# A change to a kernel

A Trainium2 kernel in raw Bass. Each change is traced through the code before it is run; then its result is given, and at the end why.

## The inputs

From the reference program:

~~~python
D_MODEL = 1024
BATCH = 1
SEQ = 256
DEPTH = 2
DEC_BATCH = 1
DEC_SEQ = 64
PAST_LEN = 256
CHUNK = 64
MLA_HEADS = 8
Q_RANK = 256
KV_RANK = 256
NOPE_DIM = 64
ROPE_DIM = 32
V_DIM = 64
ROPE_THETA = 10000.0
Q_BLOCK = 128
ATTN_SCALE = (NOPE_DIM + ROPE_DIM) ** -0.5
MLSTM_HEADS = 4
MLSTM_DH = 128
MLSTM_WIDTH = MLSTM_HEADS * MLSTM_DH
GMLP_GROUPS = 4
GMLP_DG = 128
GMLP_WIDTH = GMLP_GROUPS * GMLP_DG
GMLP_CHUNK = 128
BRANCH_WIDTH = 512
N_BRANCH = 3
N_EXPERTS = 16
N_GROUPS = 4
EXPERTS_PER_GROUP = N_EXPERTS // N_GROUPS
TOP_K = 2
D_EXPERT = 256
D_SHARED = 256
DN_ALPHA = (2 * DEPTH) ** 0.25
DN_BETA = (8 * DEPTH) ** -0.25
EPS = 1e-5
IN_SIZES = (Q_RANK, KV_RANK, ROPE_DIM, MLSTM_WIDTH, MLSTM_WIDTH, MLSTM_WIDTH,
            MLSTM_HEADS, MLSTM_HEADS, MLSTM_WIDTH, GMLP_WIDTH, GMLP_WIDTH, N_BRANCH * D_MODEL)
D_IN = sum(IN_SIZES)
FGATE_OFF = sum(IN_SIZES[:7])
kernel_name = 'streaming_hybrid_mla_mlstm_gmlp_moe'
~~~

The reference program's inputs, by name, type and shape:

~~~text
x_prompt: float32 [1, 256, 1024]
x_sample: float32 [1, 64, 1024]
cache_mla_ckv: float32 [2, 1, 256, 256]
cache_mla_krope: float32 [2, 1, 256, 32]
state_mlstm_c: float32 [2, 1, 4, 128, 128]
state_mlstm_n: float32 [2, 1, 4, 128]
state_mlstm_m: float32 [2, 1, 4]
w_in: float32 [2, 1024, 6696]
b_in: float32 [2, 6696]
q_norm_g: float32 [2, 256]
kv_norm_g: float32 [2, 256]
w_uq: float32 [2, 256, 768]
w_ukv: float32 [2, 256, 1024]
gmlp_ln_g: float32 [2, 512]
gmlp_ln_b: float32 [2, 512]
gmlp_ws: float32 [2, 4, 128, 128]
gmlp_bs: float32 [2, 4, 128]
w_branch: float32 [2, 3, 512, 1024]
w_out: float32 [2, 1024, 1024]
ln1_g: float32 [2, 1024]
ln1_b: float32 [2, 1024]
router_w: float32 [1024, 16]
router_b: float32 [16]
moe_w_gate: float32 [2, 16, 1024, 256]
moe_w_up: float32 [2, 16, 1024, 256]
moe_w_down: float32 [2, 16, 256, 1024]
shared_w_gate: float32 [2, 1024, 256]
shared_w_up: float32 [2, 1024, 256]
shared_w_down: float32 [2, 256, 1024]
ln2_g: float32 [2, 1024]
ln2_b: float32 [2, 1024]
~~~

## The kernel

This version passes the check below. Parts that the changes do not touch are left out, as marked.

~~~python
from contextlib import ExitStack
import concourse.bass as bass
import numpy as np
from concourse import mybir
F32, F16 = mybir.dt.float32, mybir.dt.float16
ALU = mybir.AluOpType
ACT = mybir.ActivationFunctionType
AXX = mybir.AxisListType.X
P = 128
DM, L = 1024, 2
TP, TS, PAST = 256, 64, 256
T = TP + TS
KD = DM // P
HEADS, NOPE, ROPE, VD, RANK = 8, 64, 32, 64, 256
MH, DH, CH = 4, 128, 64
NCH = T // CH
GW = 512
EXPERTS, GROUPS, PER_GROUP, DE = 16, 4, 4, 256
ALPHA = (2 * L) ** 0.25
EPS = 1e-5
ATT_SCALE = (NOPE + ROPE) ** -0.5
KSCALE = DH ** -0.5
NEG = -1e30
MROW = NOPE + ROPE
KATT = MROW + 2
KEYS = PAST + T
KH = KEYS // 2
WS = 64.0
XS = 4.0
UN = 1.0 / (WS * XS)
GS = 1024.0
CAP = P
H0 = 2 * T
SLOTS = 4
LEAD = 3
RAW = 8
BLK = 8 * P
FRONT = 9
# ... lines 39 to 41 left out
O0 = B0 + 12
# ... lines 43 to 45 left out
NB = D1 + EXPERTS + 1
assert D1 + EXPERTS + 1 == NB
def slot(l, n):
    return (l * NB + n) % SLOTS
C_FRONT, C_MLSTM, C_GATE = 0, 6, 22
C_QG, C_KVG, C_L1G, C_L1B, C_L2G, C_L2B, NPAR = 46, 48, 50, 58, 66, 74, 82
TILES = [(0, P), (P, P), (2 * P, TS)]
class Signal:
    def __init__(self, ctx, nc, name, per, before=0):
        self.sem, self.per, self.before = ctx.enter_context(nc.semaphore(name)), per, before
    def value(self, layer, n):
        return layer * self.per + (n + self.before)
def build_trunk(nc, d):
    with ExitStack() as ctx:
        def sb(name, shape, dt=F32):
            return ctx.enter_context(nc.sbuf_tensor(name, shape, dt))
        def sig(name, per, before=0):
            return Signal(ctx, nc, name, per, before)
        w32 = sb("w32", [P, RAW, BLK])
        whi = sb("whi", [P, SLOTS, BLK], F16)
        wlo = sb("wlo", [P, SLOTS, BLK], F16)
# ... lines 67 to 69 left out
        acc = sb("acc", [P, KD * T])
# ... lines 71 to 80 left out
        HEND = H0 + 2 * EXPERTS * CAP
# ... lines 82 to 94 left out
        mhi = arena_b[:, 0:4 * T].bitcast(F16).rearrange("p (n t) -> p n t", t=T)
        mlo = arena_b[:, 4 * T:8 * T].bitcast(F16).rearrange("p (n t) -> p n t", t=T)
# ... lines 97 to 186 left out
        bank = [ctx.enter_context(nc.psum_tensor(f"bank{i}", [P, 512], F32)) for i in range(8)]
# ... lines 188 to 198 left out
        blk_done = sig("blk_done", NB)
# ... lines 200 to 202 left out
        z_ev = sig("z_ev", 53)
# ... lines 204 to 252 left out
        m_used = sig("m_used", 24, 4)
        m_hi = sig("m_hi", KD)
        m_lo = sig("m_lo", KD)
        acc_pre = sig("acc_pre", 2)
        y_done = sig("y_done", 2 * KD)
        y_sq = sig("y_sq", 2 * KD)
        y_sum = sig("y_sum", 2)
# ... lines 260 to 271 left out
        g_tr = sig("g_tr", 1)
        g_hi = sig("g_hi", 1)
        g_lo = sig("g_lo", 1)
        gm_set = sig("gm_set", 1)
        pos_ps = sig("pos_ps", 1)
        oh_set = sig("oh_set", 1)
        most_set = sig("most_set", 1)
        xt_ps = sig("xt_ps", 12)
        xt_ev = sig("xt_ev", 12)
        gt_h = sig("gt_h", 1)
        gt_l = sig("gt_l", 1)
        xg_ps = sig("xg_ps", 20)
        xg_ev = sig("xg_ev", 20)
        ot_ps = sig("ot_ps", GROUPS)
        ot_ev = sig("ot_ev", GROUPS, 1)
        yg_hi = sig("yg_hi", 2 * GROUPS)
        yg_lo = sig("yg_lo", 2 * GROUPS, 2)
        e_tanh = sig("e_tanh", EXPERTS)
        e_free = sig("e_free", EXPERTS, 2)
        e_prod = sig("e_prod", EXPERTS, 2)
        e_hi = sig("e_hi", EXPERTS)
        e_lo = sig("e_lo", EXPERTS)
        sums = sig("sums", 8)
        gb_ps = sig("gb_ps", EXPERTS)
        u_tanh = sig("u_tanh", 2 * (EXPERTS + 1))
        u_free = sig("u_free", 2 * (EXPERTS + 1))
        u_prod = sig("u_prod", 2 * (EXPERTS + 1))
        u_hi = sig("u_hi", 2 * (EXPERTS + 1))
        u_lo = sig("u_lo", 2 * (EXPERTS + 1))
        N_CONST = 13
        block = ctx.enter_context(nc.Block())
        @block.sync
        def _(sp):
            H = KD // 2 * T
            sp.dma_start(xT[:, 0:H], d["x"][:, 0:H]).then_inc(x_in.sem, 16)
            sp.dma_start(xT[:, H:KD * T], d["x"][:, H:KD * T]).then_inc(x_in2.sem, 16)
            def load(n):
                sp.dma_start(w32[:, n % RAW, :], d["w"][n * P:(n + 1) * P, :]
                             ).then_inc(loaded[n % RAW].sem, 16)
            for n in range(SLOTS):
                load(n)
                if n == 0:
                    sp.dma_start(par[:, :], d["par"]).then_inc(par_in.sem, 16)
            for dst, name in ((ident[:, :], "ident"), (mmask[:, :], "mmask"),
                              (scan_keep[:, :], "scan_keep"), (mats16[:, :, :], "mats16"),
                              (slot_no[:, :], "slot_no"),
                              (m_init[:, :], "m_init"),
                              (cosT[:, :], "cos"), (sinT[:, :], "sin"),
                              (rw[:, :, :], "rw"), (exp_sel[:, :], "exp_sel"),
                              (rank4[:, :, :], "rank4"), (rank16[:, :, :], "rank16")):
                sp.dma_start(dst, d[name]).then_inc(consts_in.sem, 16)
            sp.dma_start(rb[:, :, :].rearrange("p a e -> p (a e)"),
                         d["rb"].partition_broadcast(P)).then_inc(consts_in.sem, 16)
            def front_out(l):
                sp.wait_ge(c_hi.sem, c_hi.value(l, 3))
                sp.dma_start(d["ckv"][bass.ds(l * P, P), :],
                             kv_out[:, :, :].rearrange("p k t -> p (k t)")).then_inc(stored.sem, 16)
                sp.wait_ge(kr_done.sem, kr_done.value(l, 1))
                sp.dma_start(d["kr_out"][bass.ds(l * ROPE, ROPE), :], kr[:, PAST:KEYS]
                             ).then_inc(stored.sem, 16)
                sp.wait_ge(r_arg.sem, r_arg.value(l, 1))
                sp.dma_start(d["m_out"][bass.ds(l * MH, MH), :], m_at[:, :]).then_inc(stored.sem, 16)
            def key_rows(l):
                sp.wait_ge(c_lo.sem, c_lo.value(l, 3))
                sp.dma_start(k_att[NOPE:MROW, :, :], kr.unsqueeze(1).broadcast_to([ROPE, 4, KEYS])
                             ).then_inc(att_rows.sem, 16)
                sp.dma_start(k_att[MROW:KATT, :, :],
                             d["att_mask"][:, T:T + KEYS].unsqueeze(1).broadcast_to([2, 4, KEYS])
                             ).then_inc(att_rows.sem, 16)
            def query_rows(l):
                sp.wait_ge(num_ps.sem, num_ps.value(l, MH))
                sp.dma_start(q_att[MROW:KATT, :, :],
                             d["att_mask"][:, 0:T].unsqueeze(1).broadcast_to([2, 4, T])
                             ).then_inc(att_rows.sem, 16)
# ... lines 346 to 362 left out
            for n in range(SLOTS, L * NB):
                if n >= RAW:
                    sp.wait_ge(lo_done.sem, n - RAW + 1)
                load(n)
                if n % NB == U0 and n < NB * (L - 1):
                    layer_load(n // NB + 1)
                if n % NB == M0 + RAW + 2:
# ... lines 370 to 380 left out
        def _(pool):
            nc.gpsimd.memset(ones[:, :], 1.0).then_inc(consts_set.sem, 1)
            nc.gpsimd.memset(ones_dm[:, :], 1.0 / DM).then_inc(consts_set.sem, 1)
            nc.gpsimd.memset(eps_col[:, :], EPS).then_inc(consts_set.sem, 1)
            nc.gpsimd.memset(m_at[:, :], 0.0).then_inc(consts_set.sem, 1)
            nc.gpsimd.memset(stat[:, :, :], 1.0).then_inc(consts_set.sem, 1)
            nc.gpsimd.memset(gm16[:, :, :], 0.0).then_inc(consts_set.sem, 1)
            for first in (num_ps, att_done, dc_ps, h_done, g_done, s_ps, sp_ps, o_lo, t_sb, stored,
                          m_used, yg_lo, e_free, e_prod, ot_ev):
                pool.sem_inc(first.sem, first.before)
        N_SET = 6
        @block.scalar
        def _(act):
            A = nc.scalar.activation
            def hi_at(l, n):
                n += l * NB
                if n < L * NB:
                    act.wait_ge(loaded[n % RAW].sem, 16 * (n // RAW + 1))
                    if n >= SLOTS:
                        act.wait_ge(blk_done.sem, n + 1 - SLOTS)
                    A(whi[:, n % SLOTS, :], w32[:, n % RAW, :], ACT.Copy, scale=WS
                      ).then_inc(hi_done.sem, 1)
# ... lines 403 to 417 left out
            def square(l, k, c):
                act.wait_ge(y_done.sem, y_done.value(l, KD * k + c + 1))
                if c >= 4:
                    act.wait_ge(sq_sum.sem, sq_sum.value(l, (KD - 1) * k + max(1, c - 4)))
                A(ysq[:, c % 4, :], acc[:, c * T:(c + 1) * T], ACT.Square).then_inc(y_sq.sem, 1)
            act.wait_ge(x_in.sem, 16)
            for c in range(KD):
# ... lines 425 to 431 left out
            for l in range(0, L):
                def hi_lead(g):
                    hi_at(l, g + LEAD)
# ... lines 435 to 517 left out
                for h in range(0, MH):
                    g0 = h * MPER + M0
                    def evac(step, dst, func, par_t, col, scale=UN):
                        act.wait_ge(blk_done.sem, blk_done.value(l, g0 + (step + 1)))
                        A(dst, bank[(M0 + step) % 4][:, 0:T], func, scale=scale,
                          bias=par_t[:, bass.ds(col, 1)]).then_inc(z_ev.sem, 1)
                    def hi_m(step):
                        hi_at(l, g0 + (step + LEAD))
# ... lines 526 to 567 left out
                    def hi_a(step):
                        hi_at(l, g0 + (step + LEAD))
# ... lines 570 to 584 left out
                    def gate_tanh(j):
                        act.wait_ge(blk_done.sem, blk_done.value(l, g0 + (3 + j)))
                        A(gates[:, bass.ds((hf * 6 + (12 + j)) * T, T)],
                          bank[j % 4][:, 0:T], ACT.Tanh, scale=UN / 2,
                          bias=par_h[:, bass.ds(hf * 6 + (C_GATE + 12 + j), 1)]).then_inc(z_ev.sem, 1)
# ... lines 590 to 616 left out
                    def out_hi(p):
                        act.wait_ge(o_ps.sem, o_ps.value(l, hf * 6 + (3 * p + 3)))
                        A(br_hi[:, bass.ds((hf * 2 + p) * T, T)], bank[7][:, 0:T], ACT.Copy,
                          scale=XS).then_inc(o_hi.sem, 1)
# ... lines 621 to 635 left out
                for c in range(KD):
                    act.wait_ge(m_used.sem, m_used.value(l, 17 + c))
                    A(mhi[:, c, :], acc[:, c * T:(c + 1) * T], ACT.Copy, scale=UN * XS / 2
                      ).then_inc(m_hi.sem, 1)
                act.wait_ge(m_lo.sem, m_lo.value(l, KD))
                if l:
                    act.wait_ge(x_res.sem, x_res.value(l - 1, 1))
                A(acc[:, :], xT[:, :], ACT.Copy, scale=ALPHA).then_inc(acc_pre.sem, 1)
                act.wait_ge(stored.sem, stored.value(l, 16 * (4 + 2 * MH)))
                A(rw_hi[:, :, :], rw[:, :, :], ACT.Copy, scale=WS).then_inc(rw_h.sem, 1)
# ... lines 646 to 650 left out
                UPB = [(U0 + j) % 4 for j in range(4)]
                UE = 2 * (EXPERTS + 1)
                def x_tokens(j):
                    for n in range(3 * j, 3 * j + 3):
                        act.wait_ge(xt_ps.sem, xt_ps.value(l, n + 1))
                        A(x_tok[:, n * 512:(n + 1) * 512], bank[4 + n % 3][:, :], ACT.Copy
                          ).then_inc(xt_ev.sem, 1)
# ... lines 658 to 663 left out
                def shared_tanh(f):
                    act.wait_ge(blk_done.sem, blk_done.value(l, U0 + 2 * f + 1))
                    A(ht[:, :], bank[UPB[2 * f]][:, 0:T], ACT.Tanh, scale=UN / 2).then_inc(u_tanh.sem, 1)
                def shared_hi(f):
                    act.wait_ge(u_prod.sem, u_prod.value(l, f + 1))
                    A(hhi[:, f * T:(f + 1) * T], h2[:, :], ACT.Copy, scale=UN * UN * XS / 2
                      ).then_inc(u_hi.sem, 1)
# ... lines 671 to 679 left out
                def gates_hi():
                    act.wait_ge(g_sel.sem, g_sel.value(l, 1))
                    A(gt_hi[:, :, :], rt[:, 7], ACT.Copy, scale=GS).then_inc(gt_h.sem, 1)
                act.wait_ge(most_set.sem, most_set.value(l, 1))
                def expert_hi(e, W, h0):
                    g0 = e * 4 + (U0 + 4)
                    for f in range(2):
# ... lines 687 to 694 left out
                        A(hhi[:, bass.ds((e * 2 + f) * W + h0, W)], h2[:, 0:W], ACT.Copy,
                          scale=UN * UN * XS / (2 * GS)).then_inc(u_hi.sem, 1)
                fits = act.value_load(most_i[0:1, 0:1]) < CAP + 1
                with act.If(fits):
# ... lines 699 to 711 left out
                    for gg in range(0, GROUPS // 2):
                        for g2 in range(2):
                            act.wait_ge(ot_ps.sem, ot_ps.value(l, gg * 2 + (g2 + 1)))
                            A(slot_tok[:, bass.ds((gg * 2 + g2) * T, T)], bank[7][:, 0:T], ACT.Copy,
                              scale=1 / (UN * XS)).then_inc(ot_ev.sem, 1)
                            for qq in range(0, 2):
                                for e2 in range(2):
                                    e = gg * 8 + qq * 2 + (4 * g2 + e2)
                                    g0 = e * 4 + (U0 + 4)
                                    def hi_e(j):
                                        hi_at(l, g0 + (j + LEAD))
# ... lines 723 to 726 left out
                                    A(ht[:, 0:2 * CAP], bank[UPB[2 * e2]][:, 0:2 * CAP], ACT.Tanh,
                                      scale=UN / 2).then_inc(e_tanh.sem, 1)
                                    hi_e(3)
                                    act.wait_ge(xg_ps.sem, xg_ps.value(l, e + 5))
# ... lines 731 to 735 left out
                                    A(hhi[:, bass.ds(e * (2 * CAP) + H0, 2 * CAP)], h2[:, 0:2 * CAP],
                                      ACT.Copy, scale=UN * UN * XS / (2 * GS)).then_inc(e_hi.sem, 1)
                    def group_out(g, g2, hf):
                        act.wait_ge(blk_done.sem, blk_done.value(l, g * 4 + ((D0, D1)[hf] + 5)))
                        A(y_hi[:, bass.ds(g * 512, 512)], bank[(4, 2)[hf] + g2][:, :], ACT.Copy,
                          scale=UN * XS).then_inc(yg_hi.sem, 1)
                    for gg in range(0, GROUPS // 2):
                        for g2 in range(2):
# ... lines 744 to 794 left out
        def _(dve):
            V = nc.vector
            def lo_at(l, n):
                n += l * NB
                if n < L * NB:
                    dve.wait_ge(hi_done.sem, n + 1)
                    V.scalar_tensor_tensor(wlo[:, n % SLOTS, :], w32[:, n % RAW, :], WS,
                                           whi[:, n % SLOTS, :], ALU.mult, ALU.subtract
                                           ).then_inc(lo_done.sem, 1)
            def ln_vector(l, k, gain, bias):
                last = l == L - 1 and k == 1
                par_g = par_c if last else par_x
                dve.wait_ge(ln_musq.sem, ln_musq.value(l, k + 1))
                V.tensor_tensor(var[:, 0, :], bank[5 + 2 * k][:, 0:T], mu[:, 1, :], ALU.subtract)
                dve.drain()
                V.tensor_scalar(var[:, 0, :], var[:, 0, :], 0.0, None, ALU.max).then_inc(ln_var.sem, 1)
                V.tensor_copy(mu[:, 0, :], bank[4 + 2 * k][:, 0:T])
                dve.drain()
                def centred(c):
                    V.tensor_tensor(acc[:, c * T:(c + 1) * T], acc[:, c * T:(c + 1) * T], mu[:, 0, :],
                                    ALU.subtract)
                def scaled(c):
                    V.scalar_tensor_tensor(xT[:, c * T:(c + 1) * T], acc[:, c * T:(c + 1) * T],
                                           par_g[:, gain + c:gain + c + 1], ln_r[:, :], ALU.mult, ALU.mult
                                           ).then_inc(ln_t.sem, 1)
                def split(c):
                    dve.wait_ge(x_hi.sem, x_hi.value(l, KD * k + c + 1))
                    V.scalar_tensor_tensor(xlo[:, c, :], xT[:, c * T:(c + 1) * T],
                                           par_x[:, bias + c:bias + c + 1], xhi[:, c, :],
                                           ALU.add, ALU.subtract).then_inc(x_split.sem, 1)
                for c in range(5):
                    centred(c)
                dve.drain()
                dve.wait_ge(ln_std.sem, ln_std.value(l, k + 1))
                scaled(0)
                scaled(1)
                for c in range(2, 5):
                    scaled(c)
                    centred(c + 3)
                dve.drain()
                for c in range(5, KD):
                    scaled(c)
                if not last:
                    for c in range(KD):
                        split(c)
            def residual(l, k, c, b):
                V.scalar_tensor_tensor(acc[:, c * T:(c + 1) * T], bank[b][:, 0:T], UN,
                                       acc[:, c * T:(c + 1) * T], ALU.mult, ALU.add
                                       ).then_inc(y_done.sem, 1)
                if c:
                    dve.drain()
                    a = V.tensor_tensor(var[:, 0, :], acc[:, 0:T] if c == 1 else var[:, 0, :],
                                        acc[:, c * T:(c + 1) * T], ALU.add)
                if c == KD - 1:
                    a.then_inc(y_sum.sem, 1)
                if c > 1:
                    add_square(l, k, c - 1)
                if c == KD - 1:
                    add_square(l, k, c)
            def add_square(l, k, c):
                dve.wait_ge(y_sq.sem, y_sq.value(l, KD * k + c + 1))
                dve.drain()
                V.tensor_tensor(var[:, 1, :], ysq[:, 0, :] if c == 1 else var[:, 1, :], ysq[:, c % 4, :],
                                ALU.add).then_inc(sq_sum.sem, 1)
            for c in range(KD):
                dve.wait_ge(x_hi.sem, c + 1)
                V.scalar_tensor_tensor(xlo[:, c, :], xT[:, c * T:(c + 1) * T], XS, xhi[:, c, :],
                                       ALU.mult, ALU.subtract).then_inc(x_split.sem, 1)
            for n in range(LEAD + 1):
                lo_at(0, n)
            dve.wait_ge(consts_set.sem, N_SET)
            for l in range(0, L):
                def lo_lead(g):
                    n = g + LEAD
                    lo_at(l, n)
                lo_lead(1)
                dve.wait_ge(z_ev.sem, z_ev.value(l, 1))
# ... lines 872 to 898 left out
                for c in range(NCH):
                    s = c if c < 4 else 5
                    e = (c + 1) * CH - 1
                    dve.drain()
# ... lines 903 to 912 left out
                def chunks(ap):
                    return ap.rearrange("p (c t) -> p c t", t=CH)
                V.tensor_tensor(chunks(r_x[:, 1, 0:TP]), chunks(r_x[:, 0, 0:TP]), m_p, ALU.add)
                V.tensor_scalar(r_x[:, 1, TP:T], r_x[:, 0, TP:T], m_at[:, 5:6], None, ALU.add)
# ... lines 917 to 927 left out
                def tok_out(b, dst2, dst1, row, last):
                    V.scalar_tensor_tensor(dst2, bank[b][:, 0:2 * P].rearrange("p (i n) -> p i n", i=2),
                                           UN, row.unsqueeze(1).broadcast_to([P, 2, P]), ALU.mult,
                                           ALU.add)
                    V.scalar_tensor_tensor(dst1, bank[b][0:TS, 2 * P:3 * P], UN, row[0:TS, :],
                                           ALU.mult, ALU.add).then_inc(last.sem, 1)
                for i in range(4):
# ... lines 935 to 973 left out
                    def lo_m(step):
                        lo_at(l, g0 + (step + LEAD))
# ... lines 976 to 1007 left out
                    def decay(c):
                        return mrow_i[:, bass.ds(h * T + (c * CH + CH - 1), 1)]
# ... lines 1010 to 1080 left out
                for hf in range(0, 2):
                    g0 = hf * APER + A0
                    def lo_a(step):
                        lo_at(l, g0 + (step + LEAD))
                    dve.wait_ge(s_ps.sem, s_ps.value(l, hf * 6))
                    dve.wait_ge(blk_done.sem, blk_done.value(l, g0 + 1))
                    V.scalar_tensor_tensor(qr_t[:, 0, :], bank[6][:, 0:T], UN, cosT[:, :], ALU.mult,
                                           ALU.mult)
                    V.scalar_tensor_tensor(qr_t[:, 1, :], bank[7][:, 0:T], UN, sinT[:, :], ALU.mult,
                                           ALU.mult)
                    dve.drain()
# ... lines 1092 to 1099 left out
                    for j in range(2):
                        V.tensor_scalar(v_kv[:, 2 * j:2 * j + 2, :], bank[4 + j][:, :].rearrange(
                            "p (i n) -> p i n", i=2), UN, None, ALU.mult)
                    V.tensor_scalar(v_kv[0:TS, 4, :], bank[6][0:TS, 0:2 * P], UN, None, ALU.mult
                                    ).then_inc(v_ev.sem, 1)
                    def out_lo(p):
                        dve.wait_ge(o_hi.sem, o_hi.value(l, hf * 2 + (p + 1)))
                        V.scalar_tensor_tensor(br_lo[:, bass.ds((hf * 2 + p) * T, T)],
                                               bank[7][:, 0:T], XS,
                                               br_hi[:, bass.ds((hf * 2 + p) * T, T)], ALU.mult,
                                               ALU.subtract).then_inc(o_lo.sem, 1)
                    for j in range(6):
# ... lines 1112 to 1116 left out
                        dve.wait_ge(s_ps.sem, s_ps.value(l, u + 1))
                        w = 2 if j % 3 < 2 else 1
                        if w == 2:
                            V.tensor_reduce(sm[:, 0:1], b[:, 0:P], AXX, ALU.max)
                            V.tensor_reduce(sm[:, 1:2], b[:, P:3 * P], AXX, ALU.max)
                        else:
                            V.tensor_reduce(sm[:, 0:1], b[:, 0:T], AXX, ALU.max)
                        dve.drain()
# ... lines 1125 to 1129 left out
                        if w == 2:
                            V.tensor_scalar(prob[:, j % 2, 0:P], prob[:, j % 2, 0:P], sm[:, 6:7], None,
                                            ALU.mult)
                            V.tensor_scalar(prob[:, j % 2, P:3 * P], prob[:, j % 2, P:3 * P],
                                            sm[:, 7:8], None, ALU.mult).then_inc(p_norm.sem, 1)
                        else:
                            V.tensor_scalar(prob[:, j % 2, 0:T], prob[:, j % 2, 0:T], sm[:, 6:7], None,
                                            ALU.mult).then_inc(p_norm.sem, 1)
                    out_lo(1)
                for k in range(0, 3):
                    for j in range(4):
                        lo_at(l, k * 4 + (B0 + j + LEAD))
                        dve.wait_ge(blk_done.sem, blk_done.value(l, k * 4 + (B0 + j + 1)))
                        dve.wait_ge(z_ev.sem, z_ev.value(l, 53))
                        for i in range(2):
                            c = 2 * j + i
                            if k == 0:
                                V.scalar_tensor_tensor(acc[:, c * T:(c + 1) * T],
                                                       gates[:, bass.ds(c * T, T)], 1.0,
                                                       bank[c % 4][:, 0:T], ALU.add, ALU.mult
                                                       ).then_inc(m_used.sem, 1)
                                continue
                            V.scalar_tensor_tensor(mtmp[c % 2][:, :],
                                                   gates[:, bass.ds((k * 8 + c) * T, T)], 1.0,
                                                   bank[c % 4][:, 0:T], ALU.add, ALU.mult)
                            dve.drain()
                            V.tensor_tensor(acc[:, c * T:(c + 1) * T], acc[:, c * T:(c + 1) * T],
                                            mtmp[c % 2][:, :], ALU.add).then_inc(m_used.sem, 1)
                for c in range(KD):
                    dve.wait_ge(m_hi.sem, m_hi.value(l, c + 1))
                    V.scalar_tensor_tensor(mlo[:, c, :], acc[:, c * T:(c + 1) * T], UN * XS / 2,
                                           mhi[:, c, :], ALU.mult, ALU.subtract).then_inc(m_lo.sem, 1)
                V.memset(gate_hi, 0.0)
                V.memset(gate_lo, 0.0)
                V.memset(one_hot[:, GROUPS * 3 * CAP:], 0.0)
                dve.wait_ge(rw_h.sem, rw_h.value(l, 1))
                V.scalar_tensor_tensor(rw_lo[:, :, :], rw[:, :, :], WS, rw_hi[:, :, :], ALU.mult,
                                       ALU.subtract).then_inc(rw_l.sem, 1)
                for c in range(KD):
                    lo_lead(O0 + c)
                    dve.wait_ge(acc_pre.sem, acc_pre.value(l, 1))
                    dve.wait_ge(blk_done.sem, blk_done.value(l, O0 + c + 1))
                    residual(l, 0, c, (O0 + c) % 4)
                lo_lead(U0)
                ln_vector(l, 0, C_L1G, C_L1B)
                UPB = [(U0 + j) % 4 for j in range(4)]
                UE = 2 * (EXPERTS + 1)
                dve.wait_ge(r_e.sem, r_e.value(l, 1))
                S, SB, SM, EQ, KY, O1, O2 = range(1, 8)
                V.tensor_scalar(rt[:, S], rt[:, 0], 1.0, None, ALU.add)
                dve.drain()
                V.reciprocal(rt[:, S], rt[:, S])
                dve.drain()
                V.tensor_tensor(rt[:, SB], rt[:, S], rb[:, :, :], ALU.add)
                dve.drain()
                v4 = rt[:, SB].rearrange("p i (g q) -> p (i g) q", q=PER_GROUP)
                for n, (a, b) in enumerate(((0, 1), (0, 2), (0, 3), (1, 2), (1, 3), (2, 3))):
                    V.tensor_tensor(rp[:, :, n:n + 1], v4[:, :, a:a + 1], v4[:, :, b:b + 1], ALU.add)
                dve.drain()
                def g3(n):
                    return rg[:, n]
                V.tensor_reduce(g3(0).rearrange("p i g -> p (i g)"), rp[:, :, :], AXX, ALU.max)
                dve.drain()
                V.tensor_reduce(rg[:, 1, :, 0:1], g3(0), AXX, ALU.max)
                dve.drain()
                V.tensor_tensor(g3(2), g3(0), rg[:, 1, :, 0:1].broadcast_to([P, 3, GROUPS]), ALU.is_equal)
                dve.drain()
                V.tensor_tensor(g3(3), g3(2), rank4[:, :, :], ALU.mult)
                dve.drain()
                V.tensor_reduce(rg[:, 1, :, 1:2], g3(3), AXX, ALU.max)
                dve.drain()
                V.tensor_tensor(g3(4), g3(3), rg[:, 1, :, 1:2].broadcast_to([P, 3, GROUPS]), ALU.is_equal)
                dve.drain()
# ... lines 1203 to 1250 left out
                def hidden(n, ready1, f, W, c0, gate):
# ... lines 1252 to 1258 left out
                    dve.drain()
                    if gate is not None:
                        dve.wait_ge(gb_ps.sem, gb_ps.value(l, gate))
                        V.tensor_tensor(h2[:, 0:W], h1[:, 0:W], bank[4][:, 0:W], ALU.mult
                                        ).then_inc(u_prod.sem, 1)
                    else:
                        V.tensor_copy(h2[:, 0:W], h1[:, 0:W]).then_inc(u_prod.sem, 1)
                    dve.wait_ge(u_hi.sem, u_hi.value(l, n + 1))
                    scale = UN * UN * XS / (2 if gate is None else 2 * GS)
                    V.scalar_tensor_tensor(hlo[:, bass.ds(c0, W)], h2[:, 0:W], scale,
                                           hhi[:, bass.ds(c0, W)], ALU.mult, ALU.subtract
                                           ).then_inc(u_lo.sem, 1)
                dve.wait_ge(most_set.sem, most_set.value(l, 1))
                lo_lead(U0 + 2)
                dve.wait_ge(gt_h.sem, gt_h.value(l, 1))
                V.scalar_tensor_tensor(gt_lo[:, :, :], rt[:, 7], GS, gt_hi[:, :, :], ALU.mult,
                                       ALU.subtract).then_inc(gt_l.sem, 1)
                lo_lead(U0 + 3)
                def shared_lo():
                    for f in range(2):
                        hidden(f, U0 + (2 * f + 2), f, T, f * T, None)
                def expert_lo(e, W):
                    g0 = e * 4 + (U0 + 4)
                    for f in range(2):
                        lo_at(l, g0 + (2 * f + LEAD))
                        lo_at(l, g0 + (2 * f + 1 + LEAD))
                        hidden(e * 2 + (2 + f), g0 + (2 * f + 2), f, W, (e * 2 + f) * W + H0, e + 1)
                def half_out(hf):
                    dve.wait_ge(acc_pre.sem, acc_pre.value(l, 2))
                    for c in range(4):
                        dve.wait_ge(sums.sem, sums.value(l, 4 * hf + c + 1))
                        residual(l, 1, 4 * hf + c, ((0, 1, 2, 3), (4, 5, 0, 1))[hf][c])
                fits = dve.value_load(most_i[0:1, 0:1]) < CAP + 1
                with dve.If(fits):
                    shared_lo()
                    dve.wait_ge(g_hi.sem, g_hi.value(l, 1))
                    V.tensor_tensor(gate_lo[0:EXPERTS, :], bank[4][0:EXPERTS, :], gate_hi[0:EXPERTS, :],
                                    ALU.subtract).then_inc(g_lo.sem, 1)
                    lo_lead(U0 + 4)
                    W2 = 2 * CAP
                    def two(ap):
                        return ap.rearrange("p (f n) -> p f n", f=2)
                    for ee in range(0, EXPERTS // 2):
                        for e2 in range(2):
                            e = ee * 2 + e2
                            g0 = e * 4 + (U0 + 4)
                            def lo_e(j):
                                lo_at(l, g0 + (j + LEAD))
                            lo_e(1)
                            lo_e(2)
                            lo_e(3)
                            dve.wait_ge(e_tanh.sem, e_tanh.value(l, e + 1))
                            V.scalar_tensor_tensor(h1[:, 0:W2], ht[:, 0:W2], 1.0,
                                                   bank[UPB[2 * e2]][:, 0:W2], ALU.add, ALU.mult)
                            dve.drain()
                            dve.wait_ge(blk_done.sem, blk_done.value(l, g0 + 4))
                            V.tensor_tensor(h1[:, 0:W2], h1[:, 0:W2], bank[UPB[2 * e2 + 1]][:, 0:W2],
                                            ALU.mult).then_inc(e_free.sem, 1)
                            dve.drain()
                            dve.wait_ge(gb_ps.sem, gb_ps.value(l, e + 1))
                            V.tensor_tensor(two(h2[:, 0:W2]), two(h1[:, 0:W2]),
                                            bank[4 + 2 * e2][:, 0:CAP].unsqueeze(1).broadcast_to(
# ... lines 1321 to 1323 left out
                            V.scalar_tensor_tensor(hlo[:, bass.ds(e * W2 + H0, W2)], h2[:, 0:W2],
                                                   UN * UN * XS / (2 * GS),
                                                   hhi[:, bass.ds(e * W2 + H0, W2)], ALU.mult,
                                                   ALU.subtract).then_inc(e_lo.sem, 1)
                    def group_out(g, g2, hf):
                        dve.wait_ge(yg_hi.sem, yg_hi.value(l, g + (4 * hf + 1)))
                        V.scalar_tensor_tensor(y_lo[:, bass.ds(g * 512, 512)],
                                               bank[(4, 2)[hf] + g2][:, :], UN * XS,
                                               y_hi[:, bass.ds(g * 512, 512)], ALU.mult, ALU.subtract
                                               ).then_inc(yg_lo.sem, 1)
# ... lines 1334 to 1377 left out
        def _(pe):
            M = nc.tensor.matmul
            TR = nc.tensor.transpose
            def group(out, subs, s, rhs):
                n = 0
                for k, sub in enumerate(subs):
                    for w, part in ((whi, 0), (whi, 1), (wlo, 0)):
                        ins = M(out, w[:, s, sub * P:(sub + 1) * P], rhs(part, k), start=(n == 0),
                                stop=(n == 3 * len(subs) - 1))
                        n += 1
                return ins
            def x_rhs(part, k):
                return (xlo if part else xhi)[:, k, :]
            def ready(l, n):
                pe.wait_ge(lo_done.sem, lo_done.value(l, n + 1))
            def z_block(l, n, s, b):
                ready(l, n)
                group(bank[b][:, 0:T], range(8), s, x_rhs).then_inc(blk_done.sem, 1)
            def tok_block(l, n, s, b):
                ready(l, n)
                for i, (t0, m) in enumerate(TILES):
                    j = 0
                    for k in range(KD):
                        for x, w in ((xhi, whi), (xhi, wlo), (xlo, whi)):
                            ins = M(bank[b][0:m, i * P:(i + 1) * P], x[:, k, t0:t0 + m],
                                    w[:, s, k * P:(k + 1) * P], start=(j == 0), stop=(j == 3 * KD - 1))
                            j += 1
                ins.then_inc(blk_done.sem, 1)
            def stats(l, k):
                pe.wait_ge(y_sum.sem, y_sum.value(l, k + 1))
                M(bank[4 + 2 * k][:, 0:T], ones_dm[:, :], var[:, 0, :], start=True, stop=True)
                pe.wait_ge(sq_sum.sem, sq_sum.value(l, (k + 1) * (KD - 1)))
                M(bank[5 + 2 * k][:, 0:T], ones_dm[:, :], var[:, 1, :], start=True, stop=True
                  ).then_inc(ln_ps.sem, 1)
            def hi_passes(places, k):
                for b, s in places:
                    for w in (whi, wlo):
                        M(bank[b][:, 0:T], w[:, s, k * P:(k + 1) * P], xhi[:, k, :],
                          start=(k == 0 and w is whi), stop=False)
            def lo_passes(b, s, ready_x=None):
                for k in range(KD):
                    if ready_x is not None:
                        pe.wait_ge(x_split.sem, ready_x(k))
                    a = M(bank[b][:, 0:T], whi[:, s, k * P:(k + 1) * P], xlo[:, k, :], start=False,
                          stop=(k == KD - 1))
                a.then_inc(blk_done.sem, 1)
            pe.wait_ge(consts_set.sem, N_SET)
            for l in range(0, L):
                def z_wait(n):
                    pe.wait_ge(z_ev.sem, z_ev.value(l, n))
# ... lines 1428 to 1465 left out
                    def zb(step, freed_z, freed_v=None):
                        pe.wait_ge(z_ev.sem, z_ev.value(l, h * 7 + freed_z - 1))
                        if freed_v is not None:
                            pe.wait_ge(tokv.sem, tokv.value(l, freed_v))
                        return (l, g0 + step, slot(l, g0 + step), (M0 + step) % 4)
# ... lines 1471 to 1523 left out
                for hf in range(0, 2):
# ... lines 1525 to 1534 left out
                    a.then_inc(blk_done.sem, 1)
                    ready(l, g0 + 1)
                    pe.wait_ge(z_ev.sem, z_ev.value(l, hf * 10 + 33))
                    pe.wait_ge(t_sb.sem, t_sb.value(l, hf * 6))
                    for j in range(4):
                        k0 = (j % 2) * KH
                        group(bank[j][:, 0:KH], (2 * (j // 2), 2 * (j // 2) + 1), s1,
                              lambda part, k: (kv_lo if part else kv_hi)[:, k, k0:k0 + KH])
                    pe.wait_ge(q_ev.sem, q_ev.value(l, hf + 1))
                    pe.wait_ge(q_rot.sem, q_rot.value(l, hf + 1))
                    for i in range(5):
                        n = P if i < 4 else TS
                        j = 0
                        for k in range(2):
                            for x, w in ((kv_hi, whi), (kv_hi, wlo), (kv_lo, whi)):
                                a = M(bank[4 + i // 2][0:n, (i % 2) * 2 * P:(i % 2 + 1) * 2 * P],
                                      x[:, k, i * P:i * P + n],
# ... lines 1552 to 1555 left out
                    def scores(j):
# ... lines 1557 to 1565 left out
                        if r < 2:
                            hh = 2 * p + r
                            for q in range(2):
                                a = M(b[:, P * q:P * q + P * (q + 1)],
                                      q_att[0:KATT, hh, P * q:P * (q + 1)],
                                      k_att[0:KATT, hh, PAST:PAST + P * (q + 1)], start=True, stop=True)
                        else:
                            for r_ in range(2):
                                hh = 2 * p + r_
# ... lines 1575 to 1578 left out
                    def transposes(j):
                        pe.wait_ge(p_norm.sem, p_norm.value(l, hf * 6 + (j + 1)))
                        if j:
                            pe.wait_ge(t_sb.sem, t_sb.value(l, hf * 6 + j))
                        for i in range(3):
                            n = P if j % 3 < 2 or i < 2 else TS
                            a = TR(bank[6][0:n, i * P:(i + 1) * P], prob[:, j % 2, i * P:i * P + n],
                                   ident[:, :])
                        a.then_inc(t_ps.sem, 1)
                    def values(j):
                        p, r = j // 3, j % 3
                        pe.wait_ge(t_sb.sem, t_sb.value(l, hf * 6 + (j + 1)))
                        if j == 3:
                            pe.wait_ge(o_lo.sem, o_lo.value(l, hf * 2 + 1))
                        for r_ in ((r,) if r < 2 else (0, 1)):
                            vc = slice((2 * p + r_) * VD, (2 * p + r_ + 1) * VD)
                            o = bank[7][VD * r_:VD * (r_ + 1), :]
                            if r < 2:
                                M(o[:, 0:P], v_kv[:, 2, vc], prob_t[:, j % 2, 0, :], start=True,
                                  stop=True)
                                M(o[:, P:2 * P], v_kv[:, 2, vc], prob_t[:, j % 2, 1, :], start=True,
                                  stop=False)
                                a = M(o[:, P:2 * P], v_kv[:, 3, vc], prob_t[:, j % 2, 2, :],
                                      start=False, stop=True)
                            else:
                                qs = slice(TS * r_, TS * (r_ + 1))
                                for n, (kt, rows_) in enumerate(((0, P), (1, P), (4, TS))):
                                    a = M(o[:, TP:T], v_kv[0:rows_, kt, vc],
                                          prob_t[0:rows_, j % 2, n, qs], start=(n == 0), stop=(n == 2))
                        a.then_inc(o_ps.sem, 1)
                    for j in range(6):
                        scores(j)
                        if j:
                            transposes(j - 1)
                        if j >= 2:
                            values(j - 2)
                        pe.wait_ge(z_ev.sem, z_ev.value(l, hf * 10 + (34 + j)))
                        z_block(l, g0 + (2 + j), slot(l, g0 + 2 + j), j % 4)
                    transposes(5)
                    values(4)
                    values(5)
                for k in range(0, 3):
                    pe.wait_ge(z_ev.sem, z_ev.value(l, 53))
                    pe.wait_ge(bc_lo.sem, bc_lo.value(l, 2 * MH))
                    pe.wait_ge(o_lo.sem, o_lo.value(l, 4))
                    for j in range(4):
                        ready(l, k * 4 + (B0 + j))
                        for i in range(2):
                            c = 2 * j + i
                            pe.wait_ge(m_used.sem, m_used.value(l, k * 8 + (c - 3)))
                            a = group(bank[c % 4][:, 0:T], range(4 * i, 4 * i + 4), slot(l, B0 + j),
                                      lambda part, kt: (br_lo if part else br_hi)[
                                          :, bass.ds((k * 4 + kt) * T, T)])
                        a.then_inc(blk_done.sem, 1)
                for c in range(KD):
                    ready(l, O0 + c)
                    if c >= 4:
                        pe.wait_ge(y_done.sem, y_done.value(l, c - 3))
                    for k in range(KD):
                        if c == 0:
                            pe.wait_ge(m_lo.sem, m_lo.value(l, k + 1))
                        for w, m in ((whi, mhi), (whi, mlo), (wlo, mhi)):
                            a = M(bank[(O0 + c) % 4][:, 0:T], w[:, slot(l, O0 + c), k * P:(k + 1) * P],
                                  m[:, k, :], start=(k == 0 and w is whi and m is mhi),
                                  stop=(k == KD - 1 and w is wlo))
                    a.then_inc(blk_done.sem, 1)
                stats(l, 0)
                UPB = [(U0 + j) % 4 for j in range(4)]
                EYE, LE, ONE = (mats16[:, n, :] for n in range(3))
                pe.wait_ge(rw_l.sem, rw_l.value(l, 1))
                ready(l, U0 + 2)
                def router(k, passes):
                    for i in range(3):
                        t0 = min(i * P, T - P)
                        for x, w in passes:
                            a = M(bank[(4, 5, 7)[i]][:, i * EXPERTS:(i + 1) * EXPERTS], x[:, k, t0:t0 + P],
                                  w[:, k, :], start=(k == 0 and x is xhi and w is rw_hi),
                                  stop=(k == KD - 1 and x is xlo))
                    return a
                places = [(UPB[j], slot(l, U0 + j)) for j in range(3)]
                for k in range(KD):
                    pe.wait_ge(x_hi.sem, x_hi.value(l, k + 1))
                    hi_passes(places, k)
                    router(k, ((xhi, rw_hi), (xhi, rw_lo)))
                for k in range(KD):
                    pe.wait_ge(x_split.sem, x_split.value(l, k + 1))
                    a = router(k, ((xlo, rw_hi),))
                a.then_inc(r_ps.sem, 1)
                for b, s in places:
                    lo_passes(b, s)
                for j in range(4):
                    if j == 3:
                        z_block(l, U0 + j, slot(l, U0 + j), UPB[j])
                    if j == 3:
                        pe.wait_ge(most_set.sem, most_set.value(l, 1))
                    for n in range(3 * j, 3 * j + 3):
# ... lines 1675 to 1679 left out
                        for c in range(4):
                            a = M(bank[4 + n % 3][:, c * P:(c + 1) * P],
                                  (xlo if part else xhi)[:, 4 * half + c, t0:t0 + P], EYE, start=True,
                                  stop=True)
                        a.then_inc(xt_ps.sem, 1)
                    if j == 1:
                        pe.wait_ge(gm_set.sem, gm_set.value(l, 1))
                        for i in range(4):
                            for k in range(min(i, 2) + 1):
                                o = 64 + 4 * i if i < 3 else 80
                                a = M(bank[7][:, o:o + GROUPS], LE if k == i else ONE, gm16[:, k, :],
                                      start=(k == 0), stop=(k == min(i, 2)))
                        a.then_inc(pos_ps.sem, 1)
                def gate_rows(out, e, col, W):
                    M(out, exp_sel[:, bass.ds(e * P, P)], gate_hi[:, bass.ds(col, W)], start=True,
                      stop=False)
                    M(out, exp_sel[:, bass.ds(e * P, P)], gate_lo[:, bass.ds(col, W)], start=False,
                      stop=True).then_inc(gb_ps.sem, 1)
                half0, half1 = (0, 1, 2, 3), (4, 5, 0, 1)
                def down(l, n, s, banks, expert, first, last):
                    ready(l, n)
                    for kt in range(2):
                        for i, b in enumerate(banks):
                            for w, h_ in ((whi, hhi), (whi, hlo), (wlo, hhi)):
                                a = M(bank[b][:, 0:T], w[:, s, (4 * kt + i) * P:(4 * kt + i + 1) * P],
                                      h_[:, bass.ds((expert * 2 + kt) * T, T)],
                                      start=(first and kt == 0 and w is whi and h_ is hhi),
                                      stop=(last and kt == 1 and w is wlo))
                    a.then_inc(blk_done.sem, 1)
                def gather(b, g, q):
                    for c in range(4):
                        for i in range(3):
                            a = M(bank[b][:, c * P:(c + 1) * P],
                                  x_tok[:, bass.ds(q * 1536 + (i * 512 + c * P), P)],
                                  one_hot[:, bass.ds(g * (3 * CAP) + i * CAP, CAP)], start=(i == 0),
                                  stop=(i == 2))
                    a.then_inc(xg_ps.sem, 1)
                fits = pe.value_load(most_i[0:1, 0:1]) < CAP + 1
                with pe.If(fits):
# ... lines 1719 to 1726 left out
                    for i in range(3):
                        for part in (gt_hi, gt_lo):
                            a = M(bank[4][0:EXPERTS, :], part[:, i, :], slots[:, :, i, :],
                                  start=(i == 0 and part is gt_hi), stop=(i == 2 and part is gt_lo))
                    a.then_inc(g_tr.sem, 1)
                    for gg in range(0, GROUPS // 2):
# ... lines 1733 to 1762 left out
                    def group_down(g, g2, hf):
# ... lines 1764 to 1767 left out
                        if hf:
                            pe.wait_ge(y_done.sem, y_done.value(l, KD + 4))
                        pe.wait_ge(yg_lo.sem, yg_lo.value(l, g + (4 * hf - 1)))
                        for q in range(4):
# ... lines 1772 to 1800 left out
                    scatter(0, half0)
                    pe.wait_ge(y_done.sem, y_done.value(l, KD + 2))
                    down(l, D1, slot(l, D1), half1, 0, True, False)
                    for gg in range(0, GROUPS // 2):
# ... lines 1805 to 1808 left out
                with pe.Else():
# ... lines 1810 to 1834 left out
                    pe.sem_inc(sums.sem, 4)
                    pe.wait_ge(y_done.sem, y_done.value(l, KD + 2))
                    down(l, D1, slot(l, D1), half1, 0, True, False)
                    with pe.Fori(0, 3) as i:
# ... lines 1839 to 1846 left out
    def kt(w):
        return w.reshape(-1, P, w.shape[1]).transpose(1, 0, 2)
# ... lines 1849 to 1853 left out
    def cols(i):
        gate = np.full(P, -1)
        gate[0:MH] = gi + np.arange(MH)
        gate[32:32 + MH] = gf + np.arange(MH)
        gate[2 * ROPE:3 * ROPE] = kr + np.arange(ROPE)
        gate[3 * ROPE:P] = kr + swap
        tile = lambda base, n: base + n * P + np.arange(P)
        front = [gate, tile(cq, 0), tile(cq, 1), tile(ckv, 0), tile(ckv, 1)]
        heads = [[tile(q, h), tile(k, h), tile(v, h), tile(go, h), tile(gu, h)] for h in range(MH)]
        return front, [tile(gv, n) for n in range(4)], heads, [tile(gt, n) for n in range(24)]
# ... lines 1864 to 1869 left out
    for hf in range(2):
# ... lines 1871 to 1875 left out
        def take(a, c):
            return np.where(c >= 0, a[..., np.maximum(c, 0)], np.float32(0))
# ... lines 1878 to 1892 left out
        for hf in range(2):
# ... lines 1894 to 1916 left out
def _constants():
# ... lines 1918 to 1932 left out
    c = dict(
        cos=np.tile(np.concatenate([cos, cos]), (4, 1)), sin=np.tile(np.concatenate([-sin, sin]), (4, 1)),
# ... lines 1935 to 1943 left out
_OUTS = dict(y=(P, KD * T), ckv=(L * P, 2 * T), kr_out=(L * ROPE, T), m_out=(L * MH, 8),
             gv_out=(L * TS, GW), c_prompt=(L * MH * P, DH + 1), c_sample=(L * MH * P, DH + 1))
def kernel(**inputs):
# ... lines 1947 to 1953 left out
    arrays = dict(
        x=x.T.reshape(KD, P, T).transpose(1, 0, 2).reshape(P, KD * T), w=w, par=par, rows=rows,
        rb=np.tile(inp["router_b"], 3), rw=inp["router_w"].reshape(KD, P, EXPERTS).transpose(1, 0, 2),
# ... lines 1957 to 1963 left out
    d = {n: nc.dram_tensor(f"in_{n}", a.shape, mybir.dt.from_np(a.dtype), kind="ExternalInput").ap()
         for n, a in arrays.items()}
    d.update({n: nc.dram_tensor(f"out_{n}", s, F32, kind="ExternalOutput").ap() for n, s in _OUTS.items()})
    d["head_rows"] = nc.dram_tensor("head_rows", (1, 3 * MH * T), F32, kind="Internal").ap()
# ... lines 1968 to 1981 left out
~~~

## The check

Each version is built for the chip and then run in the instruction-level simulator with its race detector on. The run must end, and the outputs must be finite and agree with the reference within bounds. A version can fail by a data race, a semaphore race, a deadlock, NaN or inf, wrong values, a read of memory that it has not written, or a refusal by the build. The simulator fills memory that was never written with NaN and refuses most reads of bytes that still belong to an earlier tile.

## Change 1, to the kernel above

~~~diff
--- before.py
+++ after.py
@@ -299,6 +299,8 @@
         u_hi = sig("u_hi", 2 * (EXPERTS + 1))
         u_lo = sig("u_lo", 2 * (EXPERTS + 1))
         N_CONST = 13
+        def out_bank(c):
+            return bank[4 + c if c < 3 else (O0 + c) % 4]
         block = ctx.enter_context(nc.Block())
         @block.sync
         def _(sp):
@@ -838,7 +840,7 @@
                     for c in range(KD):
                         split(c)
             def residual(l, k, c, b):
-                V.scalar_tensor_tensor(acc[:, c * T:(c + 1) * T], bank[b][:, 0:T], UN,
+                V.scalar_tensor_tensor(acc[:, c * T:(c + 1) * T], b[:, 0:T], UN,
                                        acc[:, c * T:(c + 1) * T], ALU.mult, ALU.add
                                        ).then_inc(y_done.sem, 1)
                 if c:
@@ -1169,7 +1171,7 @@
                     lo_lead(O0 + c)
                     dve.wait_ge(acc_pre.sem, acc_pre.value(l, 1))
                     dve.wait_ge(blk_done.sem, blk_done.value(l, O0 + c + 1))
-                    residual(l, 0, c, (O0 + c) % 4)
+                    residual(l, 0, c, out_bank(c))
                 lo_lead(U0)
                 ln_vector(l, 0, C_L1G, C_L1B)
                 UPB = [(U0 + j) % 4 for j in range(4)]
@@ -1287,7 +1289,7 @@
                     dve.wait_ge(acc_pre.sem, acc_pre.value(l, 2))
                     for c in range(4):
                         dve.wait_ge(sums.sem, sums.value(l, 4 * hf + c + 1))
-                        residual(l, 1, 4 * hf + c, ((0, 1, 2, 3), (4, 5, 0, 1))[hf][c])
+                        residual(l, 1, 4 * hf + c, bank[((0, 1, 2, 3), (4, 5, 0, 1))[hf][c]])
                 fits = dve.value_load(most_i[0:1, 0:1]) < CAP + 1
                 with dve.If(fits):
                     shared_lo()
@@ -1630,15 +1632,27 @@
                                       lambda part, kt: (br_lo if part else br_hi)[
                                           :, bass.ds((k * 4 + kt) * T, T)])
                         a.then_inc(blk_done.sem, 1)
-                for c in range(KD):
-                    ready(l, O0 + c)
-                    if c >= 4:
-                        pe.wait_ge(y_done.sem, y_done.value(l, c - 3))
+                ready(l, O0 + 2)
+                for k in range(KD):
+                    pe.wait_ge(m_hi.sem, m_hi.value(l, k + 1))
+                    for c in range(3):
+                        for w in (whi, wlo):
+                            M(out_bank(c)[:, 0:T], w[:, slot(l, O0 + c), k * P:(k + 1) * P],
+                              mhi[:, k, :], start=(k == 0 and w is whi), stop=False)
+                for c in range(3):
                     for k in range(KD):
                         if c == 0:
                             pe.wait_ge(m_lo.sem, m_lo.value(l, k + 1))
+                        a = M(out_bank(c)[:, 0:T], whi[:, slot(l, O0 + c), k * P:(k + 1) * P],
+                              mlo[:, k, :], start=False, stop=(k == KD - 1))
+                    a.then_inc(blk_done.sem, 1)
+                for c in range(3, KD):
+                    ready(l, O0 + c)
+                    if c == 7:
+                        pe.wait_ge(y_done.sem, y_done.value(l, 4))
+                    for k in range(KD):
                         for w, m in ((whi, mhi), (whi, mlo), (wlo, mhi)):
-                            a = M(bank[(O0 + c) % 4][:, 0:T], w[:, slot(l, O0 + c), k * P:(k + 1) * P],
+                            a = M(out_bank(c)[:, 0:T], w[:, slot(l, O0 + c), k * P:(k + 1) * P],
                                   m[:, k, :], start=(k == 0 and w is whi and m is mhi),
                                   stop=(k == KD - 1 and w is wlo))
                     a.then_inc(blk_done.sem, 1)
~~~

### Trace

1. The diff, hunk by hunk.
   - Hunk 1 adds `out_bank(c)`: banks 4, 5, 6 for c = 0, 1, 2, otherwise `(O0 + c) % 4`.
   - Hunk 2 makes `residual` take a bank tensor `b` instead of an index.
   - Hunk 3 passes `out_bank(c)` in layer norm 1's residual.
   - Hunk 4 wraps the `half_out` index in `bank[...]`.
   - Hunk 5 rewrites the PE output projection. Blocks O0..O0+2 run k-major on `mhi` behind `m_hi`, then three `mlo` passes run behind `m_lo`. Blocks 3..7 keep the old form, with one `y_done` wait at c = 7.

2. Names and types. `4 + c if c < 3 else (O0 + c) % 4` parses as `(4 + c) if ...`. `bank` is built earlier in the same function and `O0` is a module constant. The DVE's later unpacking binds `O1, O2`, not `O0`. `b[:, 0:T]` on the tensor gives the same operand as `bank[b][:, 0:T]`. Both printed callers of `residual` pass tensors. Lines 1334 to 1377 are not printed, so a direct call there cannot be checked; `half_out` is the printed helper for those banks.

3. Bank map. Let r = O0 % 4. Blocks 3, 4, 5, 6 use r+3, r, r+1, r+2 (mod 4), which are four distinct banks among 0..3. Block 7 uses r+3 again, the bank of block 3. Blocks 0, 1, 2 use 4, 5, 6. The only reuse inside the projection is therefore 7 over 3. `y_done.value(l, 4)` is met when the fourth residual, c = 3, has finished reading. The dropped waits at c = 4, 5, 6 used to protect banks of blocks 0, 1, 2, which have moved away.

4. Are banks 0..3 free of branch readers when blocks 3..6 write them? The last branch reads are DVE instructions, each followed by the one that increments `m_used`, up to value 24. ACT waits `m_used.value(l, 17 + c)`, which is 24 at c = 7, before the eighth `m_hi`. PE waits for `m_hi` 8 and then `m_lo` 8 before block 3. The reads are ordered, directly through the DVE's `m_lo` as well.

5. Are banks 4, 5, 6 free when block 0 starts, possibly with only `m_hi` 1 reached?
   - Bank 6 was last written by `transposes(5)` of hf = 1. `values(5)` waits `t_sb.value(l, 12)`, and `transposes(j)` itself relies on `t_sb` j before overwriting bank 6, so that signal marks the evacuation.
   - Banks 4 and 5 held `v_kv` inputs and, it appears, scores. The line choosing the scores bank is left out, as is the exponential. `transposes(5)` waits `p_norm.value(l, 12)`, raised after normalising `prob`, which is computed after the max reduction and the exponential of those scores.
   - The `v_kv` reads come earlier in DVE program order than those normalisations.
   - Bank 7 is not in the new set.
   - The branch loop writes only `bank[c % 4]`.
   PE passed these waits before reaching the new code, so no reader of 4..6 is outstanding.

6. Does the open accumulation survive interleaving? For k = 0, the trip is bank 4 whi start=True, wlo start=False, then bank 5 the same, then bank 6. At k = 1..7 every start is False. The Trainium skill's PSUM page says a starting matmul clears the written bits of its own 2 KiB bank only. Three groups in three banks leave each other's bits intact. The `mlo` passes add with start=False and end with stop at k = 7. Each group totals whi·mhi + wlo·mhi + whi·mlo over eight k, the same 24 products as before in another order. T = 320 fp32 columns is 1280 bytes, within a bank.

7. Are the three weight slots resident together? Slots of n, n+1, n+2 are distinct modulo 4. `ready(l, O0 + 2)` needs lo_done at O0 + 3 within the layer. The DVE produces it in the branch loop at k = 2, j = 3: `lo_at(l, 8 + B0 + 3 + 3)` = B0 + 14 = O0 + 2, before it waits on that block. The matching ACT conversion needs blk_done of O0 - 1, all earlier blocks. It must be issued ahead of the later `m_hi` trips, because `m_used` 23 and 24 follow that `lo_at`, and the printed `m_hi` loop holds no `hi_at`. No cycle with PE appears, since PE finishes the branch blocks before asking.

8. Can a slot be overwritten too early? Block O0 + 4 shares O0's slot. Its ACT write waits blk_done ≥ O0 + 1, raised by the last `mlo` matmul of c = 0. All earlier reads of that slot, the wlo ones of the first phase included, precede it, and matmuls complete in program order. O0 + 3 lands in the fourth slot once blk_done is O0. Increments still arrive in the order 0, 1, 2, 3 and so on, one per block, eight in all.

9. Progress of the tail.
   - c = 3: the DVE runs `lo_lead(O0)` = O0 + 3 before waiting for block 0. PE waits only for that.
   - c = 4: `lo_lead(O0 + 1)` follows residual 0, which needs block 0, already signalled.
   - c = 7: it needs lo of O0 + 7 from `lo_lead(O0 + 4)`, after residual 3, and ACT needs blk_done O0 + 4, block 3 done. PE signals block 3 before stopping.
   - Residual 3 may then wait in `add_square` for a square of an earlier chunk, which needs only earlier `y_done` values. ACT lines 646 to 650 are left out, but their `hi` waits are on earlier blocks, and none of those became later in PE's dependency order.

10. Does PE read `mhi` or `mlo` too soon? Chunk k of `mhi` is written by ACT with the (k+1)th `m_hi`; PE waits for exactly k + 1. Chunk k of `mlo` is written with the (k+1)th `m_lo`, waited for at c = 0. Blocks 1 and 2 follow in the same stream, and blocks 3..7 follow `m_lo` 8. The arena writes are unchanged, and a read moved earlier stays behind its writer.

11. Next users of the moved banks. `residual` reads 4, 5, 6 after `blk_done` O0 + c + 1, while PE works on other banks. `stats(l, 0)` writes bank 4 after `y_sum`, raised in residual 7's chain, so reads of 4, 5 and 6 are past. Its bank 5 write comes after `sq_sum`. The router (4, 5, 7), `places` and `xt` transfers to 4..6 follow that wait. Banks r..r+3 were read before `y_sum` too. No overlap remains.

12. Operands are legal: fp16 stationary and moving operands as before, PSUM output, and a DVE instruction with one PSUM input. The second layer uses the same offsets through `value` and `slot`.

13. Weighing. No fault follows from the printed lines. The riskiest new access is block 0's first write to bank 4 early in the `m_hi` chain, closed by `pe.wait_ge(p_norm.sem, ...)` in `transposes(5)` together with the `t_sb` wait in `values(5)` for bank 6. Next is the shortened `y_done` protection, closed by the bank map of step 3. The forecast is that the version passes; what remains uncertain is the unprinted ACT and DVE lines.

Verdict before the run: it passes the check (chance of passing: 91 in 100).

### Result

The version passed the check.

## Why change 1 passed

A near version failed with a data race:

~~~text
PsumBankConflict: PSUM bank conflict (core 0): DVE READ(bank2) and the earlier PE WRITE(bank2) both use PSUM bank 2, partitions 0-31, and nothing orders them: the earlier instruction is PE instruction #2323 and engine DVE is only synchronized with PE instructions through #2314.
Prior Instruction I-10986 :  PE Matmult out=[dt.float32@bank2_set:[[512, 128], [1, 320]]] in=[dt.float16@arena_b_set+320:[[10880, 128], [1, 320]], dt.float16@whi_set+2176:[[4096, 128], [1, 128]]] start_tensor_calc=False stop_tensor_calc=False tile_size=(128, 128) tile_position=(0, 0) 
[cut]
~~~

From that version to this one (the hunks that bear on the fault; 2 others are left out):

~~~diff
--- before.py
+++ after.py
@@ -300,4 +300,6 @@
         u_lo = sig("u_lo", 2 * (EXPERTS + 1))
         N_CONST = 13
+        def out_bank(c):
+            return bank[4 + c if c < 3 else (O0 + c) % 4]
         block = ctx.enter_context(nc.Block())
         @block.sync
@@ -1170,5 +1172,5 @@
                     dve.wait_ge(acc_pre.sem, acc_pre.value(l, 1))
                     dve.wait_ge(blk_done.sem, blk_done.value(l, O0 + c + 1))
-                    residual(l, 0, c, (O0 + c) % 4)
+                    residual(l, 0, c, out_bank(c))
                 lo_lead(U0)
                 ln_vector(l, 0, C_L1G, C_L1B)
@@ -1636,5 +1638,5 @@
                     for c in range(3):
                         for w in (whi, wlo):
-                            M(bank[(O0 + c) % 4][:, 0:T], w[:, slot(l, O0 + c), k * P:(k + 1) * P],
+                            M(out_bank(c)[:, 0:T], w[:, slot(l, O0 + c), k * P:(k + 1) * P],
                               mhi[:, k, :], start=(k == 0 and w is whi), stop=False)
                 for c in range(3):
@@ -1642,14 +1644,14 @@
                         if c == 0:
                             pe.wait_ge(m_lo.sem, m_lo.value(l, k + 1))
-                        a = M(bank[(O0 + c) % 4][:, 0:T], whi[:, slot(l, O0 + c), k * P:(k + 1) * P],
+                        a = M(out_bank(c)[:, 0:T], whi[:, slot(l, O0 + c), k * P:(k + 1) * P],
                               mlo[:, k, :], start=False, stop=(k == KD - 1))
                     a.then_inc(blk_done.sem, 1)
                 for c in range(3, KD):
                     ready(l, O0 + c)
-                    if c >= 4:
-                        pe.wait_ge(y_done.sem, y_done.value(l, c - 3))
+                    if c == 7:
+                        pe.wait_ge(y_done.sem, y_done.value(l, 4))
                     for k in range(KD):
                         for w, m in ((whi, mhi), (whi, mlo), (wlo, mhi)):
-                            a = M(bank[(O0 + c) % 4][:, 0:T], w[:, slot(l, O0 + c), k * P:(k + 1) * P],
+                            a = M(out_bank(c)[:, 0:T], w[:, slot(l, O0 + c), k * P:(k + 1) * P],
                                   m[:, k, :], start=(k == 0 and w is whi and m is mhi),
                                   stop=(k == KD - 1 and w is wlo))
~~~

The risky place is the first-phase loop, where PE may write its accumulators after only `ready(l, O0 + 2)` and `m_hi.value(l, k + 1)`. At k = 0 that proves the branch read counted by `m_used.value(l, 17)`. PE's own last branch wait (k = 2, c = 7) proves 20. `ready(l, O0 + 2)` proves 21 and 22 too, since the DVE's `lo_at` for that block follows them; reads 23 and 24, of banks 2 and 3, can still be pending on DVE.

The near version wrote these groups to `bank[(O0 + c) % 4]`. Its message names a PE write to bank 2 with input `arena_b_set+320`, which is `mhi` chunk k = 1, and a DVE read of bank 2 that nothing orders. The read is likely the last `mtmp` product with c = 6, since that uses `bank[c % 4]` and is counted by `m_used` 23. The DVE instruction itself is cut.

Here `out_bank(c)` sends blocks 0, 1 and 2 to banks 4, 5 and 6, which the branch loop never uses. Banks 0 to 3 are first written at c = 3, after all eight `m_lo` waits. The DVE makes those increments after its last branch read. Before change 1, the k = 0, c = 0 `m_lo` wait gave the same protection.

The rule comes from the message, and the Trainium skill's PSUM page agrees: two engines on one bank and quadrant must be ordered. The skill also says the start flag clears bits in its own bank only, so three open groups coexist.

The trace in hindsight. The forecast was right. Steps 4 and 5 decided it: step 4 ties banks 0..3 to `m_hi` 8 and `m_lo` 8 before block 3, and step 5 clears banks 4..6 for a start at `m_hi` 1. Step 3's bank map closes the reduced `y_done` waits: only block 7 reuses a bank, that of block 3.

Step 5 rested partly on left-out lines: the bank chosen in `scores`, the exponential, and the increment of `t_sb`. Step 2 left lines 1334 to 1377 open, and step 9 lines 646 to 650. The pass settles for the simulator that no conflict, hang or bad call arose there. The chip was not run.

To carry over. When matmuls are moved ahead of a wait, list every PSUM read that the old wait also covered, and check that the weaker wait, or a different bank, still keeps each pending read apart from the new write.
